# A change to a kernel

A Trainium2 kernel in raw Bass. Each change is traced through the code before it is run; then its result is given, and at the end why.

## The inputs

From the reference program:

~~~python
D_MODEL = 1024
BATCH = 1
SEQ = 1024
DEPTH = 1
D_MIX = D_MODEL
RWKV_HEAD = 64
RWKV_HEADS = 8
RWKV_WIDTH = RWKV_HEADS * RWKV_HEAD
DECAY_LORA = 64
ICLR_LORA = 64
GATE_LORA = 128
MLA_HEADS = 8
MLA_NOPE = 64
MLA_ROPE = 32
MLA_V = 64
MLA_WIDTH = MLA_HEADS * MLA_V
Q_LORA = 384
KV_LORA = 256
ROPE_BASE = 10000.0
ATTN_BLOCK = 128
D_FF = 4 * D_MODEL
ALPHA = (2 * DEPTH) ** 0.25
BETA = (8 * DEPTH) ** -0.25
LN_EPS = 1e-5
RMS_EPS = 1e-6
GN_EPS = 64e-5
RWKV_SPLITS = [RWKV_WIDTH, RWKV_WIDTH, RWKV_WIDTH, DECAY_LORA, ICLR_LORA, GATE_LORA]
MLA_SPLITS = [Q_LORA, KV_LORA, MLA_ROPE]
RWKV_COLS = sum(RWKV_SPLITS)
MLA_COLS = sum(MLA_SPLITS)
IN_COLS = RWKV_COLS + MLA_COLS
kernel_name = "hymba_rwkv7_mla_deepnorm_layer"
_drawn_inputs = setup_inputs
def setup_inputs(seed: int = 0) -> dict:
    key = jax.random.key(seed)
    ks = jax.random.split(key, 26)
    f32 = jnp.float32
    nrm = lambda k, shape, s: jax.random.normal(k, shape, f32) * s
    L = DEPTH
    x = jax.random.normal(ks[0], (BATCH, SEQ, D_MODEL), f32)
    offset = jax.random.randint(ks[1], (BATCH, 1), 0, 4096, dtype=jnp.int32)
    positions = (offset + jnp.arange(SEQ, dtype=jnp.int32)[None, :]).astype(jnp.int32)
    return {
        "x": x,
        "positions": positions,
        "w_in": nrm(ks[2], (L, D_MODEL, IN_COLS), D_MODEL ** -0.5),
        "shift_mu": jax.random.uniform(ks[3], (L, RWKV_COLS), f32),
        "decay_w0": jax.random.uniform(ks[4], (L, RWKV_WIDTH), f32, -5.0, 1.0),
        "decay_w2": nrm(ks[5], (L, DECAY_LORA, RWKV_WIDTH), 0.1),
        "iclr_a0": nrm(ks[6], (L, RWKV_WIDTH), 0.5),
        "iclr_a2": nrm(ks[7], (L, ICLR_LORA, RWKV_WIDTH), 0.1),
        "gate_g2": nrm(ks[8], (L, GATE_LORA, RWKV_WIDTH), GATE_LORA ** -0.5),
        "k_k": 0.85 + nrm(ks[9], (L, RWKV_WIDTH), 0.05),
        "k_a": 1.0 + nrm(ks[10], (L, RWKV_WIDTH), 0.05),
        "r_k": nrm(ks[11], (L, RWKV_HEADS, RWKV_HEAD), 0.1),
        "lnx_g": 1.0 + nrm(ks[12], (L, RWKV_WIDTH), 0.1),
        "lnx_b": nrm(ks[13], (L, RWKV_WIDTH), 0.01),
        "q_norm_g": 1.0 + nrm(ks[14], (L, Q_LORA), 0.1),
        "w_uq": nrm(ks[15], (L, Q_LORA, MLA_HEADS * (MLA_NOPE + MLA_ROPE)), Q_LORA ** -0.5),
        "kv_norm_g": 1.0 + nrm(ks[16], (L, KV_LORA), 0.1),
        "w_ukv": nrm(ks[17], (L, KV_LORA, MLA_HEADS * (MLA_NOPE + MLA_V)), KV_LORA ** -0.5),
        "w_out": nrm(ks[18], (L, D_MIX, D_MODEL), BETA * D_MIX ** -0.5),
        "ln1_g": 1.0 + nrm(ks[19], (L, D_MODEL), 0.1),
        "ln1_b": nrm(ks[20], (L, D_MODEL), 0.01),
        "w_ffn1": nrm(ks[21], (L, D_MODEL, D_FF), D_MODEL ** -0.5),
        "w_ffn2": nrm(ks[22], (L, D_FF, D_MODEL), BETA * D_FF ** -0.5),
        "ln2_g": 1.0 + nrm(ks[23], (L, D_MODEL), 0.1),
        "ln2_b": nrm(ks[24], (L, D_MODEL), 0.01),
    }
def setup_inputs(seed=0):
    import zlib
    import numpy as np
    out = dict(_drawn_inputs(seed))
    spreads = {}
    factors = {'decay_w2': 5.632,
     'k_k': 61.592,
     'k_a': 17.667,
     'lnx_g': 8.275,
     'lnx_b': 64.0,
     'q_norm_g': 8.0,
     'kv_norm_g': 7.917,
     'ln1_b': 5.671,
     'ln2_b': 5.711}
    for name, (base, spread) in spreads.items():
        noise = np.random.default_rng([zlib.crc32(name.encode()), seed]).standard_normal(out[name].shape)
        drawn = base * np.exp(spread * noise) if base else spread * noise
        out[name] = __import__('jax').numpy.asarray(drawn.astype(out[name].dtype))
    for name, factor in factors.items():
        out[name] = (out[name] * factor).astype(out[name].dtype)
    return out
~~~

## The kernel

This version passes the check below. Parts that the changes do not touch are left out, as marked.

~~~python
from contextlib import ExitStack
import numpy as np
import concourse.bass as bass
from concourse import mybir
ALU = mybir.AluOpType
ACT = mybir.ActivationFunctionType
F32 = mybir.dt.float32
F32R = mybir.dt.float32r
I32 = mybir.dt.int32
AX_X = mybir.AxisListType.X
P = 128
D = 1024
S = 1024
# ... lines 14 to 16 left out
NH = 8
HD = 64
# ... lines 19 to 21 left out
QL, KVL = 384, 256
QLT, KVLT = QL // P, KVL // P
# ... lines 24 to 28 left out
CH = 64
NC_ = S // CH
# ... lines 31 to 42 left out
C_KVG = C_QG + QLT
# ... lines 44 to 73 left out
def sems(nc, ctx, *names):
    return [ctx.enter_context(nc.semaphore(n)) for n in names]
def project3(nc, outs, w_hi, w_lo, r_hi, r_lo, tiles):
    for kt in range(tiles):
        for n, (w, r) in enumerate(((w_hi, r_hi), (w_hi, r_lo), (w_lo, r_hi))):
            for b, out in enumerate(outs):
                last = nc.tensor.matmul(out, w[:, kt, :], r(kt, b), start=kt == 0 and n == 0,
                                        stop=kt == tiles - 1 and n == 2)
# ... lines 82 to 86 left out
def clear_released(nc):
    numbers = sorted(nc.released_uncleared_semaphores)
# ... lines 89 to 96 left out
        last = nc.tensor.matmul(out[:, c, tt, :], square[:, tt * P:(tt + 1) * P], ones_block[:, 0:P:HD],
                                start=True, stop=True)
# ... lines 99 to 104 left out
def up_product(nc, outs, w, i, lat_hi, lat_lo, tiles):
    cut = slice(i * P, (i + 1) * P)
    for n, c in enumerate(tiles):
        for m, (ww, r) in enumerate(((w[1], lat_hi), (w[1], lat_lo), (w[2], lat_hi))):
            lhs = ww[:, n, :, :].rearrange("p h d -> p (h d)")[:, cut]
            for b, out in enumerate(outs):
                last = nc.tensor.matmul(out, lhs, r[c][:, b * HALF:(b + 1) * HALF], start=n == 0 and m == 0,
                                        stop=n == len(tiles) - 1 and m == 2)
    return last
def input_projection(nc, mem, k, t, x, w_in, positions):
# ... lines 115 to 120 left out
    hT, cols, ident, ps = k.hT, k.cols, k.ident, k.ps
# ... lines 122 to 126 left out
    k.w_rot = up_weights(mem, "w_rot", 70, 73, [P, QLT, NH, ROPE])
    k.w_key = up_weights(mem, "w_key", 26, 34, [P, KVLT, NH, HD])
    k.w_val = up_weights(mem, "w_val", 86, 82, [P, KVLT, NH, HD])
    k.w_nope_raw = mem.at("w_nope_raw", 76, [P, QLT, NH, HD])
    k.lat_hi = [mem.at(f"latent_hi{c}", kb, [P, S], F32R) for c, kb in enumerate((38, 42, 46, 50, 114))]
    k.lat_lo = [mem.at(f"latent_lo{c}", kb, [P, S], F32R) for c, kb in enumerate((94, 98, 102, 14, 18))]
# ... lines 133 to 138 left out
    square = mem.at("latent_square", 14, [P, QLT, S])
# ... lines 140 to 145 left out
    logw = mem.at("logw", 22, [P, NC_, CH])
    wide = mem.at("norm_wide", 22, [P, S])
    low = mem.at("low_keys", 22, [P, NC_, CH])
    beta = [mem.at(f"beta_tile{j}", kb, [P, NC_, CH]) for j, kb in enumerate((26, 82))]
    kk = mem.at("kk_tile", 30, [P, NC_, CH])
    rate = mem.at("rate", 34, [P, S])
    undecay = mem.at("undecay_tile", 34, [P, NC_, CH])
    cum = mem.at("cum_tile", 74, [P, NC_, CH])
    decay = mem.at("decay_tile", 78, [P, NC_, CH])
# ... lines 155 to 159 left out
    LATENTS = ((T_CQ, QLT, C_QG, QL), (T_CKV, KVLT, C_KVG, KVL))
# ... lines 161 to 177 left out
    with ExitStack() as ctx:
# ... lines 179 to 205 left out
        def _(sp):
# ... lines 207 to 226 left out
            def later_weights():
# ... lines 228 to 239 left out
                for c in range(QLT):
# ... lines 241 to 288 left out
            sp.wait_ge(nope_in, 16 * QLT)
        @block.tensor
        def _(pe):
            mm = nc.tensor.matmul
# ... lines 293 to 308 left out
            def first_half(j, b, kts):
                pe.wait_ge(w_split[j], 1)
                for kt in kts:
                    pe.wait_ge(xlo_done, max(KT + 6, KT + kt + 1) if b else kt + 1)
                    for i, (w, r) in enumerate(((w_hi, x_hi), (w_hi, x_lo), (w_lo, x_hi))):
                        last = mm(ps[:, 2 * j + b, :], w[j][:, kt, :], r[:, kt, b * HALF:(b + 1) * HALF],
# ... lines 315 to 324 left out
            def slab(n, j, at=None, between=None):
                pe.wait_ge(w_split[j], n + 1)
                for kt in range(KT):
                    if kt == at:
                        between()
                    for i, (w, r) in enumerate(((w_hi, x_hi), (w_hi, x_lo), (w_lo, x_hi))):
                        for b in range(2):
                            last = mm(ps[:, 2 * j + b, :], w[j][:, kt, :], r[:, kt, b * HALF:(b + 1) * HALF],
                                      start=kt == 0 and i == 0, stop=kt == KT - 1 and i == 2)
                last.then_inc(slab_mm[j], 1)
            def latent_sums():
                pe.wait_ge(init, 1)
                for n in range(2):
                    pe.wait_ge(summed, n + 1)
                    for b in range(2):
                        last = mm(ps[:, 4 + 2 * n + b, :], ones[:], square[:, n, b * HALF:(b + 1) * HALF],
# ... lines 341 to 350 left out
            def lora(c):
# ... lines 352 to 361 left out
                for b in range(2):
                    for i, (bank, done) in enumerate(((Z, z_mm), (A_, a_mm))):
                        last = mm(ps[:, bank + b, :], w_lora[own[i], i, c * P:(c + 1) * P],
# ... lines 365 to 371 left out
            def low_products(c):
# ... lines 373 to 375 left out
                for m in range(NC_):
                    for rows in own:
                        last = mm(flat(X)[rows, m * CH:(m + 1) * CH], beta[c % 2][rows, m, :], kk[rows, m, :],
                                  start=True, stop=True)
                last.then_inc(low_mm, 1)
            for n in range(TRIPS):
# ... lines 382 to 388 left out
                elif n == 6:
# ... lines 390 to 402 left out
                elif n:
                    slab(n, 1)
            pe.wait_ge(latents_lo, QLT + KVLT)
            for done, (w, at, tiles) in enumerate(((k.w_rot, Z, range(QLT)), (k.w_key, A_, range(QLT, QLT + KVLT)))):
# ... lines 407 to 411 left out
                up_product(nc, (ps[:, at, :], ps[:, at + 1, :]), w, 0, k.lat_hi, k.lat_lo, tiles)
        @block.scalar
        def _(act):
# ... lines 415 to 430 left out
            def key_squares(c):
# ... lines 432 to 434 left out
                if c == 2:
                    act.wait_ge(latents_lo, QLT + KVLT)
# ... lines 437 to 441 left out
            def round_latents(cs):
                for c in cs:
                    act.wait_ge(normed, c + 1)
                    A(k.lat_hi[c][:], hT[:, T_CQ + c, :], ACT.Copy).then_inc(latents_hi, 1)
            def rates(c):
                act.wait_ge(z_mm, c + 1)
                if c == 0:
                    act.wait_ge(normed, QLT)
# ... lines 450 to 480 left out
            for n, (tile0, tiles, _, _) in enumerate(LATENTS):
# ... lines 482 to 485 left out
                A(square[:, n:n + tiles, :], hT[:, tile0:tile0 + tiles, :], ACT.Square).then_inc(squared, 1)
# ... lines 487 to 496 left out
            round_latents(range(QLT))
# ... lines 498 to 505 left out
            round_latents(range(QLT, QLT + KVLT))
# ... lines 507 to 525 left out
            act.wait_ge(up_in, 16 * (QLT + KVLT))
# ... lines 527 to 533 left out
        def _(dve):
# ... lines 535 to 573 left out
            def add_squares():
                for j in range(2):
                    dve.wait_ge(h_mixed[j], 3)
                for n, (_, tiles, _, _) in enumerate(LATENTS):
                    dve.wait_ge(squared, n + 1)
                    for c in range(1, tiles):
# ... lines 580 to 582 left out
                        if c < tiles - 1:
# ... lines 584 to 596 left out
            def normalise(n):
                step.wait()
                tile0, tiles, gain, _ = LATENTS[n]
                for c in range(tiles):
# ... lines 601 to 603 left out
            def latent_rest(cs):
                for c in cs:
                    dve.wait_ge(latents_hi, c + 1)
                    V.tensor_tensor(k.lat_lo[c][:], hT[:, T_CQ + c, :], k.lat_hi[c][:].bitcast(F32), ALU.subtract)\
# ... lines 608 to 624 left out
            def keys(c):
                dve.wait_ge(spread, c + 1)
                dve.wait_ge(key_rate, c + 1)
                if c == 0:
                    dve.wait_ge(normed, QLT + KVLT)
# ... lines 630 to 641 left out
            def mask_low(c):
# ... lines 643 to 647 left out
                strict = chunk_mask[:, 0:CH].rearrange("p (o n) -> p o n", o=1).to_broadcast([P, NC_, CH])
# ... lines 649 to 687 left out
            pair(5, lambda: (keys(0), latent_rest(range(QLT))),
                 lambda: (decay_keys(0), latent_rest(range(QLT, QLT + KVLT)), key_norm(1), decay_sum(1)))
# ... lines 690 to 713 left out
def mla(nc, mem, k, t):
    input_projection(nc, mem, k, t, *k.layer_in)
    hT, ident, ones, ps = k.hT, k.ident, k.ones, k.ps
    ym_hi, ym_lo = k.ym_hi, k.ym_lo
    lat_hi, lat_lo = k.lat_hi, k.lat_lo
    SETS = 3
# ... lines 720 to 725 left out
    w_nope = (k.w_nope_raw, mem.at("w_nope_hi", 197, [P, QLT, NH, HD], F32R),
              mem.at("w_nope_lo", 106, [P, QLT, NH, HD], F32R))
# ... lines 728 to 754 left out
    tops = mem.at("row_max_parts", 3.25, [P, 2, TT])
    top_r = mem.at("neg_row_max_r", 3.125, [P, TT], F32R)
    zeros = mem.at("zeros", 112, [P, HALF])
    own_hi = mem.at("own_hi", 197, [P, HALF], F32R)
    dram = lambda name, shape: nc.dram_tensor(name, shape, F32, kind="Internal").ap()
    nope_d, rope_d, key_d = ([dram(f"{n}_d{j}", [NH * rows, S]) for j in range(2)]
                             for n, rows in (("nope", HD), ("rope", ROPE), ("kn", HD)))
    clear_parts = [rows[a:min(a + P, rows.shape[0]), :]
                   for rows in (x.rearrange("(a d) -> a d", d=HALF) for x in (k.inv_d, k.inv_t_d))
                   for a in range(0, rows.shape[0], P)]
    A, O = (0, 1), (6, 7)
    T = ((2, 3), (4, 5))
    PAIRS = ((4, 5), (6, 7), (2, 3))
    flat = lambda pair, rows=slice(0, P): ps[rows, pair[0]:pair[0] + 2, :].rearrange("p b n -> p (b n)")
    lo64, hi64, pe32, sw32 = slice(0, 64), slice(64, 128), slice(64, 96), slice(96, 128)
    ONE = slice(96, 97)
# ... lines 771 to 777 stand in the diff
    BANKS = dict(TAKES)
# ... lines 779 to 789 stand in the diff
        j, _ = STAGE[name]
        rows = ROPE if kind == "rope" else HD
        first = HD if kind == "rope" else 0
        heads = range(P // rows * i, P // rows * (i + 1))
        out = []
        for src, sets_, far in ((stage_hi[j], k_hi if kind == "key" else q_hi, 0),
                                (stage_lo[j], k_lo if kind == "key" else q_lo, 1)):
            for a, h in enumerate(heads):
                if h < SETS:
                    out.append((sets_[h][first:first + rows, :], src[rows * a:rows * a + rows, :]))
            left = [a for a, h in enumerate(heads) if h >= SETS]
            if left:
                dst = {"nope": nope_d, "rope": rope_d, "key": key_d}[kind][far]
                at = rows * heads[left[0]]
                n = rows * len(left)
                out.append((dst[at:at + n, :], src[P - n:P, :]))
        return out
    def moved(name):
        j, n = STAGE[name]
        return 16 * sum(len(pieces(x)) - 2 * (i in (1, 2)) for i, x in enumerate(STAGED[:n + 1]) if STAGE[x][0] == j)
# ... lines 810 to 813 left out
    def nth(what, b):
        names = [name for name, _ in TAKES]
        return sum(b in banks for _, banks in TAKES[:names.index(what)])
    with ExitStack() as ctx:
# ... lines 818 to 823 left out
        made = sems(nc, ctx, "b_made0", "b_made1", "b_made2")
        late_made, rot_out, turn_in, turned, rot_sum, staged_hi, staged_lo, values_taken = sems(
# ... lines 826 to 838 left out
        def _(sp):
# ... lines 840 to 853 left out
            def leaves(name):
                stage_leaves(name, pieces, stage_out[STAGE[name][0]])
            def load(h):
                z = h % SETS
                for name in (("nope", h // 2), ("key", h // 2), ("rope", h // 4)):
# ... lines 859 to 862 left out
                                     (q[z][HD:HD + ROPE, :], rope_d[n][ROPE * h:ROPE * (h + 1), :]),
                                     (kk[z][0:HD, :], key_d[n][HD * h:HD * (h + 1), :])):
                        sp.dma_start(dst.bitcast(F32), src).then_inc(set_in[z], 16)
            turn(0)
            sp.dma_start(causal[:], t["causal"]).then_inc(causal_in, 16)
            leaves(STAGED[0])
            for name in STAGED[1:3]:
                stage_leaves(name, first_pieces, head0_in)
            for name in STAGED[1:3]:
                stage_leaves(name, other_pieces, stage_out[STAGE[name][0]])
            turn(1)
            for name in STAGED[3:5]:
                leaves(name)
            sp.wait_ge(zeroed, 1)
            for part in clear_parts:
                sp.dma_start(part, zeros[0:part.shape[0], :]).then_inc(zeros_out, 16)
            sp.wait_ge(values_taken, RT)
            for c in range(NB):
                sp.dma_start(solve[:, c, :, :], blocks(k.low_d, c)).then_inc(solve_in, 16)
            for h in range(NH - 1):
                if h + 1 in LATE:
                    leaves(LATE[h + 1])
                if h == 1:
                    leaves(("rope", 1))
                if h + SETS < NH:
                    load(h + SETS)
                if h == 4:
                    for j in range(2):
                        sp.wait_ge(stage_out[j], moved(STAGED[len(STAGED) - 2 + j]))
                    sp.wait_ge(late_made, len(LATE))
                    for dst, src in ((hT[:, T_K:T_K + RT, :], k.key_d), (hT[:, T_R:T_R + RT, :], k.r_d),
                                     (k.kk_all[:], k.kk_d)):
                        sp.dma_start(dst, src).then_inc(reloaded, 16)
                    for p in range(2):
                        own = slice(64 * p, 64 * p + 64)
                        sp.dma_start(k.own_merge[own, :, :], t["merge"][own, :, own]).then_inc(small_in, 16)
                        sp.dma_start(k.eye[own, :], t["ident"][own, own]).then_inc(small_in, 16)
                    sp.dma_start(k.mask[:], t["chunk_mask"]).then_inc(small_in, 16)
# ... lines 901 to 919 left out
                if h == 2:
                    sp.wait_ge(zeros_out, 16 * len(clear_parts))
                    sp.wait_ge(late_made, len(LATE))
                sp.wait_ge(y_split, 2 * h + 2)
                for b in range(2):
                    for dst, src in ((ym_hi, k.att_hi), (ym_lo, k.att_lo)):
                        sp.dma_start(dst[rows, h // 2, halves[b]].bitcast(F32), src[64 * b:64 * b + 64, :].bitcast(F32))\
# ... lines 927 to 932 left out
        def _(pe):
            mm = nc.tensor.matmul
            def left(name):
                kind, i = name
                if kind == "value":
                    pe.wait_ge(values_taken, i + 1)
                elif kind == "rot":
                    pe.wait_ge(rot_out, i + 1)
                else:
                    pe.wait_ge(staged_lo, STAGE[name][1] + 1)
            def claim(name):
                at = FRONT.index(name)
                if at >= 3:
                    left(FRONT[at - 3])
                return PAIRS[PLACE[name][0]]
# ... lines 948 to 953 stand in the diff
                return up_product(nc, [ps[:, b, :] for b in banks], k.w_key, i, lat_hi, lat_lo, range(QLT, QLT + KVLT))
            def values(i, banks):
                for b in range(2):
                    at = slice((2 * i + b) * P, (2 * i + b + 1) * P)
                    for c in range(KVLT):
                        for n, (r, w) in enumerate(((lat_hi, w_val[1]), (lat_lo, w_val[1]), (lat_hi, w_val[2]))):
                            last = mm(ps[:, banks[b], :], r[QLT + c][:, at],
                                      w[:, c, :, :].rearrange("p h d -> p (h d)"),
                                      start=c == 0 and n == 0, stop=c == KVLT - 1 and n == 2)
                return last
            PRODUCT = {"nope": queries, "rot": rotary, "key": keys_of, "value": values}
            def front(name):
                PRODUCT[name[0]](name[1], claim(name)).then_inc(made[PLACE[name][0]], 1)
            def rows_out(h):
                for b in range(2):
                    pe.wait_ge(a_free[b], FREES[b] * h)
                    pe.wait_ge(row_ready[b], h)
            def late_item(h):
                rows_out(h)
                PRODUCT[LATE[h][0]](LATE[h][1], A).then_inc(late_made, 1)
# ... lines 974 to 976 left out
            def set_ready(h):
                if h == 0:
                    pe.wait_ge(stage_out[0], moved(STAGED[0]))
                    pe.wait_ge(head0_in, 64)
                elif h < SETS:
                    for name in (("nope", h // 2), ("key", h // 2), ("rope", 0)):
# ... lines 983 to 985 left out
            def s_item(h, qt):
                z = h % SETS
                if qt == S_ORDER[0]:
                    set_ready(h)
                    if h in LATE:
                        pe.wait_ge(staged_lo, STAGE[LATE[h]][1] + 1)
                    elif h:
                        rows_out(h)
                q = q_hi[z][0:96, qt * P:(qt + 1) * P]
                for n, b in enumerate(BANKS[qt]):
# ... lines 996 to 999 left out
                    last = mm(ps[:, b, 0:width], q, k_hi[z][0:96, keys], start=True, stop=not diag)
                    if diag:
                        last = mm(ps[:, b, width - P:width], causal_r[:], ident_r[:], start=False, stop=True)
                    last.then_inc(item[b], 1)
            def m_item(h):
                for b in range(2):
# ... lines 1006 to 1008 left out
                    for n in range(4):
                        last = mm(ps[0:1, b, n * P:(n + 1) * P], top_r[:, 4 * b + n:4 * b + n + 1], ident_r[:],
                                  start=True, stop=True)
                    last.then_inc(item[b], 1)
            def st(h, kt):
# ... lines 1014 to 1017 left out
                    for b in range(2):
                        pe.wait_ge(row_ready[b], h + 1)
                for b in range(2):
                    lo = max(kt * P, b * HALF)
                    if lo >= (b + 1) * HALF:
                        continue
                    out = ps[:, T[g][b], lo - b * HALF:HALF]
                    q = slice(lo, (b + 1) * HALF)
                    keys = slice(kt * P, (kt + 1) * P)
                    diag = lo == kt * P
                    for n, (kk, qq) in enumerate(((k_hi, q_hi), (k_hi, q_lo), (k_lo, q_hi))):
                        last = mm(out, kk[z][0:97, keys], qq[z][0:97, q], start=n == 0, stop=n == 2 and not diag)
                    if diag:
                        last = mm(out[:, 0:P], ident_r[:], causal_r[:], start=False, stop=True)
                last.then_inc(st_ready, 1)
            def pv(h, kt):
# ... lines 1034 to 1039 stand in the diff
                    if lo >= (b + 1) * HALF:
                        continue
                    last = mm(ps[:, O[b], lo - b * HALF:HALF], pair[:, 64 * (h % 2):64 * (h % 2) + P],
                              probs[kt % 3][:, lo:(b + 1) * HALF], start=kt == 0, stop=kt == (3, 7)[b])
                last.then_inc(pv_done, 1)
            def sweep(h, more):
                turns = LATE_TURNS if h + 1 in LATE else TURNS
                def turn(what):
                    if what is None or not more:
                        return
                    if what == "late":
                        late_item(h + 1)
                    elif what == "m":
                        m_item(h + 1)
                    else:
                        s_item(h + 1, what)
                for kt in range(TT):
                    st(h, kt)
                    turn(turns.get(kt, (None, None))[0])
                    if kt >= 1:
                        pv(h, kt - 1)
                    turn(turns.get(kt, (None, None))[1])
                pv(h, TT - 1)
            for name in FRONT[EARLY:8]:
                front(name)
            pe.wait_ge(causal_rr, 2)
            pe.wait_ge(key_ready, 1)
            pe.wait_ge(consts_set, 1)
            for qts, name in (((7, 6), FRONT[8]), ((5, 4), FRONT[9]), ((3, 2, 1, 0), None)):
                for qt in qts:
# ... lines 1070 to 1078 stand in the diff
        @block.scalar
        def _(act):
            A_ = nc.scalar.activation
            def stage_free(name):
                j, n = STAGE[name]
                if n >= 2:
                    act.wait_ge(stage_out[j], moved(STAGED[n - 2]))
                if n in (3, 4):
                    act.wait_ge(head0_in, 64)
                return j
            def stage_product(name):
                pair, n = PLACE[name]
                j = stage_free(name)
                if made_by(name):
                    act.wait_ge(made[pair], made_by(name))
# ... lines 1094 to 1100 stand in the diff
                act.wait_ge(rot_sum, i + 1)
                A_(stage_hi[j][:], rope_a[:], ACT.Copy).then_inc(staged_hi, 1)
            def rotary_out(i):
                pair, n = PLACE[("rot", i)]
                if made_by(("rot", i)):
                    act.wait_ge(made[pair], made_by(("rot", i)))
                if i:
                    act.wait_ge(turn_in, P * i)
                    act.wait_ge(rot_sum, i)
                A_(rot_raw[:], flat(PAIRS[pair]), ACT.Copy).then_inc(rot_out, 1)
            def values_out(i):
                pair, n = PLACE[("value", i)]
                act.wait_ge(made[pair], made_by(("value", i)))
                for b in range(2):
                    last = A_(v_all[:, 2 * i + b, :, 0:3:2, :],
                              ps[:, PAIRS[pair][b], :].rearrange("p (i a d) -> p i a d", a=2, d=HD), ACT.Copy)
# ... lines 1117 to 1120 left out
            def sweep(h, more):
                late = h + 1 in LATE
# ... lines 1123 to 1148 left out
                    A_(k.att_sum[64 * b:64 * b + 64, :], ps[s_rows, O[b], :], ACT.Copy)
                for b in range(2):
                    last = A_(k.att_v[64 * b:64 * b + 64, :], ps[v_rows, O[b], :], ACT.Copy)
                last.then_inc(o_read, 1)
            rotary_out(0)
            for i, table in enumerate((cos4, sin4)):
                act.dma_start(table[:], k.trig_d[i]).then_inc(turns_in, 16)
            A_(w_nope[1][:], w_nope[0][:], ACT.Copy).then_inc(nope_hi, 1)
            stage_product(("key", 0))
            values_out(0)
            values_out(1)
            stage_product(("nope", 0))
            stage_rope(0)
            values_out(2)
            rotary_out(1)
            values_out(3)
# ... lines 1165 to 1170 stand in the diff
        def _(dve):
            step = k.dve_steps.on(dve)
            V = nc.vector
            def rotate(i):
                dve.wait_ge(turns_in, 32)
                dve.wait_ge(rot_out, i + 1)
                V.tensor_tensor(rope_a[:], rot_raw[:], cos4[:], ALU.mult).then_inc(turned, 1)
                dve.wait_ge(turn_in, P * (i + 1))
                V.tensor_tensor(rope_b[:], rope_b[:], sin4[:], ALU.mult).then_inc(turned, 1)
                dve.wait_ge(turned, 2 * i + 2)
                V.tensor_tensor(rope_a[:], rope_a[:], rope_b[:], ALU.add).then_inc(rot_sum, 1)
            def rest(name, banks=None):
                j, n = STAGE[name]
                dve.wait_ge(staged_hi, n + 1)
                src = rope_a[:] if name[0] == "rope" else flat(banks or PAIRS[PLACE[name][0]])
                V.tensor_tensor(stage_lo[j][:], src, stage_hi[j][:].bitcast(F32), ALU.subtract).then_inc(staged_lo, 1)
# ... lines 1187 to 1192 left out
            def max_row(h, between=None):
# ... lines 1194 to 1198 left out
                if between:
                    rest(between)
# ... lines 1201 to 1209 left out
            V.tensor_tensor(w_nope[2][:], w_nope[0][:], w_nope[1][:].bitcast(F32), ALU.subtract).then_inc(nope_split, 1)
            rest(("key", 0))
            step.wait()
            for z in range(SETS):
                last = V.tensor_tensor(k_lo[z][pe32, :], k.key_rot[pe32, :], k_hi[z][pe32, :].bitcast(F32), ALU.subtract)
            last.then_inc(key_ready, 1)
            rotate(0)
            rest(("nope", 0))
            rest(("rope", 0))
            dve.wait_ge(causal_in, 16)
            V.tensor_copy(causal_r[:], causal[:]).then_inc(causal_rr, 1)
            V.tensor_copy(ident_r[:], ident[:]).then_inc(causal_rr, 1)
            step.mark(V.memset(tops[:], NEG))
            step.wait()
            maxima(0, (7, 6))
            maxima(0, (5, 4))
            rest(("nope", 1))
# ... lines 1227 to 1232 stand in the diff
                for qts, n in (((7, 6), 0), ((5,), 1), ((4,), 2), ((3, 2), 3), ((1, 0), None)):
                    maxima(h + 1, qts)
                    if h == 1 and n == 1:
                        rest(("rope", 1))
                    if h and n is not None:
                        invert(h - 1, n)
                max_row(h + 1)
            for n in range(4):
                invert(NH - 2, n)
            def own_leaves():
                rows, tile = lo64, RT - 1
                dve.wait_ge(inverted, 4 * (NH - 1))
                dve.wait_ge(y_split, 2 * (NH - 2))
                step.mark(V.tensor_tensor(k.att_out[:], k.att_v[:], k.att_sum[:], ALU.mult))
                dve.wait_ge(zeros_out, 16 * len(clear_parts))
# ... lines 1248 to 1251 left out
                for b in range(2):
                    src = slice(64 * b, 64 * b + 64)
                    V.tensor_copy(ym_hi[rows, tile, halves[b]], k.att_out[src, :])
                    V.tensor_tensor(ym_lo[rows, tile, halves[b]], k.att_out[src, :], own_hi[src, :].bitcast(F32), ALU.subtract)
# ... lines 1256 to 1260 left out
        def _(pool):
# ... lines 1262 to 1283 left out
            pool.wait_ge(staged_hi, STAGE[("rope", 0)][1] + 1)
            pool.wait_ge(staged_lo, STAGE[("rope", 0)][1] + 1)
# ... lines 1286 to 1291 left out
            def solve_steps(js):
                for j in js:
# ... lines 1294 to 1298 left out
                    rest = solve[:, :, 0:j, j + 1:SB]
                    step.mark(G.tensor_tensor(rest, rest, part, ALU.add))
                    step.wait()
            for h in range(NH - 2):
# ... lines 1303 to 1308 left out
                if h == 4:
# ... lines 1310 to 1312 left out
                    pool.wait_ge(late_made, len(LATE))
# ... lines 1314 to 1321 left out
        last = nc.tensor.transpose(outs[tt // 4][:, at:at + P], wide[:, tt * P:(tt + 1) * P], ident[:])
    return last
SB = 32
NB = RT * 16 // SB
def matrices(x):
    return x.rearrange("(c m p r j) -> c m p r j", c=RT, m=NC_, p=2, j=CH)[:, :, :, 0:CH, :]
def rwkv_inputs(nc, mem, k, t):
    k.later, k.w_out = t["gate_g2"], t["w_out"]
def rwkv_chunks(nc, mem, k):
    ident, ps = k.ident, k.ps
# ... lines 1332 to 1349 left out
    inv_t, inv, low_t = ([first] + new(name, tile, copies=2)
                         for first, name in zip(k.first_tiles, ("inverse_t", "inverse", "low_t")))
# ... lines 1352 to 1355 left out
    prod = new("product", tile)
# ... lines 1357 to 1364 left out
    B_SA, B_RY, B_T1, B_X, B_KS, B_B, B_BKT, B_V = range(8)
# ... lines 1366 to 1369 left out
    with ExitStack() as ctx:
        exps, kd_ready, rd_ready, scores_mm, tr_done, sc_ready, tok_ready = sems(
            nc, ctx, "d_exps", "d_kd_ready", "d_rd_ready", "d_scores_mm", "d_tr_done", "d_sc_ready", "d_tok_ready")
        t1_mm, t1_out, xt_mm, xt_up = sems(nc, ctx, "d_t1_mm", "d_t1_out", "d_xt_mm", "d_xt_up")
# ... lines 1374 to 1376 left out
        base_in = sems(nc, ctx, "d_base_in0", "d_base_in1", "d_base_in2")
# ... lines 1378 to 1382 left out
        def _(sp):
# ... lines 1384 to 1387 left out
            for m in range(1, NC_):
# ... lines 1389 to 1394 left out
                for x, dst in ((k.inv_t_d, inv_t), (k.inv_d, inv), (k.low_d, low_t)):
                    for p in range(2):
                        sp.dma_start(dst[m % 3][own[p], :, :], matrices(x)[:, m, p].rearrange("c r j -> r c j"))\
                            .then_inc(base_in[m % 3], 16)
# ... lines 1399 to 1404 left out
        def _(pe):
            mm = nc.tensor.matmul
            def rhs_step(n):
# ... lines 1408 to 1413 left out
                for c in range(RT):
                    for p in range(2):
                        mm(ps[own[p], B_RY, cols(c)], ks[q][own[p], c, A_, :], v_tok[q][own[p], c, :],
                           start=True, stop=False)
                    for p in range(2):
                        last = mm(ps[own[p], B_RY, cols(c)], kk_all[own[p], c, now(n)], state[q][own[p], c, :],
                                  start=False, stop=True)
                last.then_inc(rhs_mm, 1)
            def sa_step(n):
                pe.wait_ge(rhs_ready, n + 1)
                pe.wait_ge(xt_up, n + 1)
                for c in range(RT):
                    for p in range(2):
                        last = mm(ps[own[p], B_SA, cols(c)], inv_t[n % 3][own[p], c, :], rhs[own[p], c, :],
                                  start=True, stop=True)
                last.then_inc(sa_mm, 1)
            def state_step(n):
# ... lines 1431 to 1433 left out
                for c in range(RT):
                    for p in range(2):
                        mm(ps[own[p], B_SA, cols(c)], bk_tok[q][own[p], K, c, :], v_tok[q][own[p], c, :],
                           start=True, stop=False)
                    for p in range(2):
                        last = mm(ps[own[p], B_SA, cols(c)], bk_tok[q][own[p], B, c, :], u[own[p], c, :],
                                  start=False, stop=True)
                last.then_inc(s_mm, 1)
            def y_step(n):
                q, a = n % 2, n % 3
                for c in range(RT):
                    for p in range(2):
                        mm(ps[own[p], B_RY, cols(Y0 + c)], state[q][own[p], c, :], rd[a][own[p], c, :],
                           start=True, stop=False)
                    for p in range(2):
                        mm(ps[own[p], B_RY, cols(Y0 + c)], v_tok[q][own[p], c, :], ks[q][own[p], c, R, :],
                           start=False, stop=False)
                    for p in range(2):
                        last = mm(ps[own[p], B_RY, cols(Y0 + c)], u[own[p], c, :], bs[q][own[p], c, :],
                                  start=False, stop=True)
                last.then_inc(y_mm, 1)
            def scores_step(m):
# ... lines 1456 to 1460 left out
                for c in range(RT):
                    for p in range(2):
                        mm(ps[own[p], B_KS, cols(2 * c + A_)], kd[q][own[p], c, :], kk_all[own[p], c, now(m)],
                           start=True, stop=True)
                    for p in range(2):
                        mm(ps[own[p], B_KS, cols(2 * c + R)], kd[q][own[p], c, :], rd[a][own[p], c, :],
                           start=True, stop=True)
                    for p in range(2):
                        last = mm(ps[own[p], B_B, cols(c)], beta[own[p], c, now(m)], rd[a][own[p], c, :],
                                  start=True, stop=True)
                last.then_inc(scores_mm, 1)
            def transposes(m):
# ... lines 1473 to 1478 left out
                for c in range(RT):
                    for p in range(2):
                        mm(ps[own[p], B_BKT, cols(B * RT + c)], beta[own[p], c, now(m)], k.eye[own[p], :],
                           start=True, stop=True)
                    for p in range(2):
                        mm(ps[own[p], B_BKT, cols(K * RT + c)], kd[q][own[p], c, :], k.eye[own[p], :],
                           start=True, stop=True)
                if m == 0:
                    pe.wait_ge(centred, 1)
                if m % 4 == 0:
                    pe.wait_ge(v_in[m // 4], 16)
                for c in range(RT):
                    for p in range(2):
                        last = mm(ps[own[p], B_V, cols(c)], hT[own[p], T_V + c, now(m)], centre[own[p], :],
                                  start=True, stop=True)
                last.then_inc(tr_done, 1)
            def product(bank, lhsT, rhs_of, at=0):
                for c in range(RT):
                    for p in range(2):
# ... lines 1498 to 1514 stand in the diff
                        pe.wait_ge(xt_up, m)
                    product(B_X, prod, inv_t[z]).then_inc(xt_mm, 1)
                    if m:
                        transposes(m)
                if chain:
                    state_step(n)
                    y_step(n)
            product(B_T1, low_t[0], inv[0]).then_inc(t1_mm, 1)
            scores_step(0)
            transposes(0)
            for m in range(NC_ + 1):
                stage(m, m > 0, m < NC_)
        @block.scalar
        def _(act):
            A = nc.scalar.activation
# ... lines 1530 to 1535 left out
            def product_out(n):
                act.wait_ge(t1_mm, n + 1)
                if n >= 1:
                    act.wait_ge(xt_mm, n)
                A(prod[:], view(B_T1), ACT.Copy).then_inc(t1_out, 1)
            def u_step(n):
                act.wait_ge(sa_mm, n + 1)
                if n >= 1:
                    act.wait_ge(y_mm, n)
                A(u[:], view(B_SA), ACT.Copy).then_inc(sa_ready, 1)
            def y_leave(n):
                act.wait_ge(y_mm, n + 1)
                A(y_all[:, :, now(n)], view(B_RY, at=Y0), ACT.Copy).then_inc(y_out, 1)
            def tokens_step(m):
                act.wait_ge(tr_done, m + 1)
                if m >= 2:
                    act.wait_ge(y_mm, m - 1)
                A(v_tok[m % 2][:], view(B_V), ACT.Copy).then_inc(v_ready, 1)
                A(bk_tok[m % 2][:].rearrange("p a c n -> p (a c) n"), view(B_BKT, 2 * RT), ACT.Copy)\
                    .then_inc(tok_ready, 1)
            A(k.att_sum[own[0], :], ps[own[0], B_BKT, :], ACT.Copy).then_inc(sums_left, 1)
            A(k.att_v[own[0], :], ps[own[1], B_BKT, :], ACT.Copy).then_inc(values_left, 1)
# ... lines 1558 to 1569 stand in the diff
                    y_leave(m - 1)
        @block.vector
        def _(dve):
            V = nc.vector
            step = k.dve_steps.on(dve)
            def r_step(m):
                if m >= 3:
                    dve.wait_ge(y_mm, m - 2)
                dve.wait_ge(exps, m)
                V.tensor_tensor(rd[m % 3][:], hT[:, T_R:T_R + RT, now(m)], decay[m % 3][:], ALU.mult)\
                    .then_inc(rd_ready, 1)
            def rhs_out(n):
                dve.wait_ge(rhs_mm, n + 1)
                if n >= 1:
                    dve.wait_ge(sa_mm, n)
                V.tensor_copy(rhs[:], view(B_RY)).then_inc(rhs_ready, 1)
# ... lines 1586 to 1612 left out
            def last_head_split(n):
# ... lines 1614 to 1617 left out
                elif n == 1:
# ... lines 1619 to 1631 left out
            for m in range(NC_ + 1):
                if m:
                    rhs_out(m - 1)
                if 0 < m < NC_:
                    mask_step(m)
                if m < NC_:
# ... lines 1638 to 1641 left out
                if m < NC_ - 1:
# ... lines 1643 to 1648 left out
        def _(pool):
            G = nc.gpsimd
            for m in range(1, NC_):
# ... lines 1652 to 1666 left out
def mix_ffn(nc, mem, k, t, out):
    ps, x1, ident = k.ps, k.x1, k.ident
# ... lines 1669 to 1723 left out
    def pieces(tag, *spec):
        made, where = [], {}
        for i, (names, raw, hi, lo) in enumerate(spec):
# ... lines 1727 to 1729 left out
            made.append((raw, mem.at(f"w{tag}_{i}_hi", hi, shape, F32R), mem.at(f"w{tag}_{i}_lo", lo, shape, F32R)))
            where.update({n: (i, j) for j, n in enumerate(names)})
        return made, where
# ... lines 1733 to 1743 left out
    def raw_of(u, name):
        made, where = wset(u)
        i, j = where[name]
        return made[i][0][:, j, :]
# ... lines 1748 to 1756 left out
    nth = lambda u, name: 7 * (u - PLAIN) + ORDER.index(name)
# ... lines 1758 to 1763 left out
    def hidden(u, name):
        if u < PLAIN and name[0] == "h":
            return first_relu[RELU[u, name]]
        return hid[("h11", "h12", "h21", "h22")[S_NAMES.index(name)]] if u == 0 else hid[name]
# ... lines 1768 to 1798 left out
    banks = lambda b, n: ps[:, b:b + n, :]
    with ExitStack() as ctx:
# ... lines 1801 to 1943 left out
        def _(pe):
# ... lines 1945 to 2017 left out
            def one(u, name, kt):
                made, where = wset(u)
                i, j = where[STILL[name]]
                _, a_hi, a_lo = made[i]
# ... lines 2022 to 2113 left out
            for u in range(PLAIN, NU):
                for name in ORDER:
# ... lines 2116 to 2118 left out
                    elif 4 <= n < 8:
                        pe.wait_ge(relu0, n + 1)
                    elif n >= 8:
# ... lines 2122 to 2155 left out
        def _(act):
# ... lines 2157 to 2164 left out
            def squares(h, c):
# ... lines 2166 to 2168 left out
                elif h:
# ... lines 2170 to 2238 left out
            def high_t(n, kt):
                made = {1: t1_made, 2: t2_made, 3: t3_made, 4: t4_made}[n]
                src = {1: b12_raw[:, kt, :], 2: xt_raw[:, kt, :], 3: t3_raw[:, kt, :], 4: xt_raw[:, HK + kt, :]}[n]
                dst = x_hi[:, kt, HI] if n == 1 else t_hi[n][:, kt, :]
                act.wait_ge(made, kt + 1)
# ... lines 2244 to 2274 left out
            def high2(q):
# ... lines 2276 to 2279 left out
                if i in COMBINED:
                    act.wait_ge(combined, COMBINED.index(i) * NP + p + 1)
# ... lines 2282 to 2306 left out
            def root2(tt):
                act.wait_ge(var2, LAST_TILES.index(tt) + 1)
                A(sd2[:, tt:tt + 1], mean_var2[:, tt, 1:2], ACT.Sqrt, bias=eps[:]).then_inc(root2_done, 1)
            def keep(i):
                dst = (p1_all, p5_all)[i]
                act.wait_ge(step_mm, NP * (i + 1))
                for h in range(2):
                    A(dst[:, 2 * h:2 * h + 2, :], banks(PAIR_BANK[i][h], 2), COPY).then_inc(copied2, 1)
# ... lines 2315 to 2325 left out
        def _(dve):
# ... lines 2327 to 2447 left out
            def low_t(n, kt):
# ... lines 2449 to 2456 left out
            for n in (3, 1, 2):
                for kt in range(HK):
                    low_t(n, kt)
# ... lines 2460 to 2470 left out
            for kt in range(HK):
                low_t(4, kt)
# ... lines 2473 to 2530 left out
            def read(i):
                dve.wait_ge(step_mm, NP * (i + 1))
                bank = PAIR_BANK[i % 2]
                if i == 2:
                    dve.wait_ge(copied2, 2)
                    for h in range(2):
                        V.tensor_tensor(u2_all[:, 2 * h:2 * h + 2, :], banks(bank[h], 2), p1_all[:, 2 * h:2 * h + 2, :], ALU.add)\
                            .then_inc(read2, 1)
                elif i == 3:
                    dve.wait_ge(read2, 2)
                    for h in range(2):
                        V.tensor_tensor(u3_all[h][:], banks(bank[h], 2), u2_all[:, 2 * h:2 * h + 2, :], ALU.add).then_inc(read2, 1)
                    dve.wait_ge(x_back, 16 * TT)
                elif i == 4:
                    dve.wait_ge(based, 6)
                    for h in range(2):
                        at = xo[:, 4 + 2 * h:6 + 2 * h, LO]
                        V.tensor_tensor(at, banks(bank[h], 2), at, ALU.add).then_inc(read2, 1)
                else:
                    for h in range(2):
                        at = xo[:, 2 * h:2 * h + 2, HI]
                        V.scalar_tensor_tensor(at, at, ALPHA, banks(bank[h], 2), ALU.mult, ALU.add).then_inc(read2, 1)
# ... lines 2553 to 2565 left out
            def finish(tt, cuts):
                dve.wait_ge(root2_done, LAST_TILES.index(tt) + 1)
# ... lines 2568 to 2575 left out
            for q in range(2, STEPS):
# ... lines 2577 to 2580 left out
                if q in BASE_AT:
                    base(BASE_AT.index(q))
                if q in STATS_AT:
                    tt = LAST_TILES[STATS_AT.index(q)]
# ... lines 2585 to 2589 left out
                if q - 2 in STATS_AT:
                    finish(LAST_TILES[STATS_AT.index(q - 2)], (slice(0, D),))
# ... lines 2592 to 2602 left out
        def _(pool):
            G = nc.gpsimd
            step = k.pool_steps.on(pool)
            def sums(u):
# ... lines 2607 to 2610 left out
                elif u == 3:
# ... lines 2612 to 2692 left out
def build(nc, t, out, debug=None):
# ... lines 2694 to 2728 left out
    with ExitStack() as ctx:
        k.dve_steps, k.pool_steps = (Steps(s) for s in sems(nc, ctx, "dve_steps", "pool_steps"))
        k.ps = ctx.enter_context(nc.psum_tensor("banks", [P, 8, HALF], F32))
# ... lines 2732 to 2739 left out
def lay_out(i):
# ... lines 2741 to 2744 left out
    last = np.concatenate([np.zeros((D, HD), np.float32), pe, pe[:, swap]], axis=1)
    w_in = np.concatenate([main, last], axis=1)
    w_in = w_in.reshape(KT, P, SLABS, P).transpose(2, 1, 0, 3)
    w_uq = i["w_uq"][0].reshape(QLT, P, NH, HD + ROPE)
# ... lines 2749 to 2764 left out
    merge = np.stack([m for mm in merge for m in (mm, mm.T)], axis=1).astype(np.int32)
# ... lines 2766 to 2789 left out
~~~

## The check

Each version is built for the chip and then run in the instruction-level simulator with its race detector on. The run must end, and the outputs must be finite and agree with the reference within bounds. A version can fail by a data race, a semaphore race, a deadlock, NaN or inf, wrong values, a read of memory that it has not written, or a refusal by the build. The simulator fills memory that was never written with NaN and refuses most reads of bytes that still belong to an earlier tile.

## Change 1, to the kernel above

~~~diff
--- before.py
+++ after.py
@@ -771,7 +771,8 @@
     halves = [slice(b * HALF, (b + 1) * HALF) for b in range(2)]
     SOLVE_FROM = (SB - 2, 20, 15, 10, 0)
     S_ORDER = list(range(TT - 1, -1, -1))
-    LATE = {1: ("nope", 2), 2: ("key", 2), 3: ("nope", 3), 4: ("key", 3)}
+    LATE = {2: ("key", 2), 3: ("nope", 3), 4: ("key", 3)}
+    late_nth = lambda h: sorted(LATE).index(h) + 1
     TURNS = {0: (7, 6), 1: (5, 4), 2: (3, 2), 3: (1, 0), 4: (None, "m")}
     LATE_TURNS = {0: ("late", None), 1: (None, 7), 2: (6, 5), 3: (4, 3), 4: (2, 1), 5: (0, None), 6: (None, "m")}
     TAKES = [(qt, (0, 1) if qt >= TT // 2 else ((TT - 1 - qt) % 2,)) for qt in S_ORDER] + [("m", (0, 1))]
@@ -779,11 +780,11 @@
     USES = [sum(b in banks for _, banks in TAKES) for b in range(2)]
     FREES = [n - 1 for n in USES]
     FRONT = (("rot", 0), ("key", 0), ("value", 0), ("value", 1), ("nope", 0), ("value", 2), ("rot", 1), ("value", 3),
-             ("nope", 1), ("key", 1))
+             ("nope", 1), ("key", 1), ("nope", 2))
     EARLY = 2
     PLACE = {name: (n % 3, n // 3) for n, name in enumerate(FRONT)}
     made_by = lambda name: PLACE[name][1] + (PLACE[name][0] >= EARLY)
-    STAGED = (("key", 0), ("nope", 0), ("rope", 0), ("nope", 1), ("key", 1), LATE[1], LATE[2], ("rope", 1), LATE[3], LATE[4])
+    STAGED = (("key", 0), ("nope", 0), ("rope", 0), ("nope", 1), ("key", 1), ("nope", 2), LATE[2], ("rope", 1), LATE[3], LATE[4])
     STAGE = {name: (n % 2, n) for n, name in enumerate(STAGED)}
     def pieces(name):
         kind, i = name
@@ -948,6 +949,13 @@
             def queries(i, banks):
                 pe.wait_ge(nope_split, 1)
                 return up_product(nc, [ps[:, b, :] for b in banks], w_nope, i, lat_hi, lat_lo, range(QLT))
+            def queries_part(i, banks, tiles):
+                for c in tiles:
+                    for n, (w, r) in enumerate(((w_nope[1], lat_hi), (w_nope[1], lat_lo), (w_nope[2], lat_hi))):
+                        for b in range(2):
+                            last = mm(ps[:, banks[b], :], w[:, c, 2 * i:2 * i + 2, :].rearrange("p h d -> p (h d)"),
+                                      r[c][:, halves[b]], start=c == 0 and n == 0, stop=c == QLT - 1 and n == 2)
+                return last
             def rotary(i, banks):
                 return up_product(nc, [ps[:, b, :] for b in banks], k.w_rot, i, lat_hi, lat_lo, range(QLT))
             def keys_of(i, banks):
@@ -1034,6 +1042,8 @@
                 pe.wait_ge(exp_done, TT * h + kt + 1)
                 if kt == 0 and h:
                     pe.wait_ge(o_read, h)
+                elif kt == 0:
+                    left(FRONT[-1])
                 pair = v_all[:, kt, h // 2, :, :].rearrange("p a d -> p (a d)")
                 for b in range(2):
                     lo = max(kt * P, b * HALF)
@@ -1070,9 +1080,12 @@
                     s_item(0, qt)
                 if name:
                     front(name)
+            last_name = FRONT[-1]
+            queries_part(last_name[1], claim(last_name), range(QLT - 1))
             m_item(0)
+            queries_part(last_name[1], PAIRS[PLACE[last_name][0]], range(QLT - 1, QLT)).then_inc(made[PLACE[last_name][0]], 1)
             pe.wait_ge(ones_set, 1)
-            for name in FRONT[-3:]:
+            for name in FRONT[-3:-1]:
                 left(name)
             for h in range(NH):
                 sweep(h, h < NH - 1)
@@ -1094,7 +1107,7 @@
                 A_(stage_hi[j][:], flat(PAIRS[pair]), ACT.Copy).then_inc(staged_hi, 1)
             def stage_late(h):
                 j = stage_free(LATE[h])
-                act.wait_ge(late_made, h)
+                act.wait_ge(late_made, late_nth(h))
                 A_(stage_hi[j][:], flat(A), ACT.Copy).then_inc(staged_hi, 1)
             def stage_rope(i):
                 j = stage_free(("rope", i))
@@ -1165,6 +1178,7 @@
             stage_product(("nope", 1))
             stage_product(("key", 1))
             row(0)
+            stage_product(FRONT[-1])
             for h in range(NH):
                 sweep(h, h < NH - 1)
         @block.vector
@@ -1227,6 +1241,7 @@
             maxima(0, (3, 2))
             maxima(0, (1, 0))
             max_row(0, ("key", 1))
+            rest(FRONT[-1])
             for h in range(NH - 1):
                 if h + 1 in LATE:
                     rest(LATE[h + 1], A)
@@ -1498,17 +1513,22 @@
                         last = mm(ps[own[p], bank, cols(at + c)], lhsT[own[p], c, :], rhs_of[own[p], c, :],
                                   start=True, stop=True)
                 return last
+            def first_product(m):
+                z = m % 3
+                pe.wait_ge(base_in[z], 96 * (m // 3 + (z > 0)))
+                product(B_T1, low_t[z], inv[z]).then_inc(t1_mm, 1)
             def stage(m, chain, ahead):
                 n, z = m - 1, m % 3
-                if ahead and m:
-                    pe.wait_ge(base_in[z], 96 * (m // 3 + (z > 0)))
-                    product(B_T1, low_t[z], inv[z]).then_inc(t1_mm, 1)
+                if ahead and m > 1:
+                    first_product(m)
                 if chain:
                     rhs_step(n)
                 if ahead and m:
                     scores_step(m)
                 if chain:
                     sa_step(n)
+                if m == 1:
+                    first_product(m)
                 if ahead:
                     pe.wait_ge(t1_out, m + 1)
                     if m >= 1:
@@ -1558,12 +1578,14 @@
             product_out(0)
             tokens_step(0)
             for m in range(NC_ + 1):
-                if 0 < m < NC_:
+                if 1 < m < NC_:
                     product_out(m)
                 if m < NC_ - 1:
                     exp_step(m + 1)
                 if m:
                     u_step(m - 1)
+                if m == 1:
+                    product_out(m)
                 if 0 < m < NC_:
                     tokens_step(m)
                 if m:
~~~

### Trace

1. Hunks in order:
 - `LATE` loses key 1; `late_nth` is new.
 - `FRONT` gains `("nope", 2)` at index 10. `STAGED[5]` becomes the literal `("nope", 2)`, the same value as before.
 - `queries_part` is a new product in two pieces (PSUM pair from `PLACE`, weights `w_nope`, latents).
 - `pv` waits `left(FRONT[-1])` at h=0, kt=0.
 - The PE prologue puts the two pieces around `m_item(0)`, increments `made[...]`, and the `left` loop shrinks to `FRONT[-3:-1]`.
 - `stage_late` waits `late_nth(h)`.
 - ACT gains `stage_product(FRONT[-1])` after `row(0)`; DVE gains `rest(FRONT[-1])` after `max_row(0, ...)`.
 - In `rwkv_chunks`, the m=1 product into `B_T1` moves after `sa_step(0)`, and ACT's `product_out(1)` moves after `u_step(0)`.

2. Placement of the new product. Index 10 gives `PLACE = (1, 3)`, so the pair is `PAIRS[1] = (6, 7)`. `claim` calls `left(FRONT[7])`, which is value 3, and so waits `values_taken >= 4`. Earlier users of that pair are key 0, nope 0 and value 3, the last two claimed in turn. The pair is free when the first piece starts.

3. Is the split accumulation sound? The first piece does c = 0, 1, with `start=c == 0 and n == 0` once per bank. `m_item(0)` then writes banks 0 and 1 with `start=True, stop=True`. The last piece does c = 2 and stops at n = 2. The Trainium skill's PSUM page says a first matmul clears written-bits only in its own 2 KiB bank and quadrants, so banks 6 and 7 keep theirs. The slice `2 * i:2 * i + 2` over heads is columns 256 to 383 for i=2, the same as `cut` in `up_product`. `nope_split` was waited on by PE at nope 0. Closed.

4. Count on `made[1]`: nope 0 gives 1, value 3 gives 2, the last piece gives 3. `made_by(("nope", 2))` is 3 + 0 = 3. It agrees.

5. Stage counts. `STAGE[("nope", 2)] = (1, 5)`. ACT's order is key 0, nope 0, rope 0, nope 1, key 1, nope 2, so `staged_hi` reaches 6 there. DVE's `rest` waits `staged_hi >= 6`, after key 1 inside `max_row`, and `staged_lo` becomes 6. `stage_free` for n=5 waits `stage_out[1] >= moved(("nope", 1))`, and nope 1 is stored by `for name in STAGED[3:5]: leaves(name)`. The n=5 staging can go ahead.

6. Can banks 6 and 7 be overwritten too early? The first other writer is `pv(0, 0)` through `O = (6, 7)`. It waits `left(FRONT[-1])`, which is `staged_lo >= 6`, after both the ACT read and the DVE read. Pairs 2 and 0 are covered by `left` of `FRONT[8]` and `FRONT[9]`. Closed.

7. `late_made`. Late items now run for heads 2, 3, 4, giving 1, 2, 3. `late_nth` gives 1, 2, 3, and the other waits use `len(LATE)`, now 3. For head 1, `s_item(1, 7)` takes `elif h: rows_out(h)`, which the late item used to do. Closed.

8. Who moves nope 2 out of `stage_hi[1]` and `stage_lo[1]`? In the kernel above, `LATE[1]` left through the SP loop: at h=0, `if h + 1 in LATE: leaves(LATE[h + 1])`. After the change 1 is not in `LATE`, so h=0 issues nothing there. The other printed calls are `leaves(STAGED[0])`, `STAGED[1:3]` in two parts, `STAGED[3:5]` (nope 1 and key 1), and `leaves(("rope", 1))` at h=1. The loop then gives key 2 at h=1, nope 3 at h=2, key 3 at h=3. `STAGED[3:5]` stops before index 5, and no hunk touches the SP block. Could an unprinted line send it? Such a line would be unchanged, and would have sent the same product a second time in the passing kernel, breaking the exact counts of `moved`. No leave for nope 2 remains.

9. What waits for that leave? `moved(("nope", 2))` sums the odd stages n = 1, 3, 5:
 - nope 0 has heads 0 and 1 directly, two pieces per source, 4 in all, less 2 for `i in (1, 2)`: 2.
 - nope 1 has head 2 directly and head 3 to DRAM: 4.
 - nope 2 has heads 4 and 5, both at or above `SETS`, one piece per source: 2.
 The sum is 8 pieces, or 128. Issued before rope 1 are only 2 + 4 pieces, so `stage_out[1]` stops at 96.

10. Follow the consumer. Rope 1 has n=7, and `stage_rope(1)` begins with `stage_free(("rope", 1))`, which waits `stage_out[1] >= moved(STAGED[5])`, that is 128. The only remaining increments on `stage_out[1]` come from rope 1 and key 3 (n=9), which sit behind it in the same stage. ACT's call is in left-out sweep lines, but DVE's printed `if h == 1 and n == 1: rest(("rope", 1))` needs `staged_hi >= 8`, so ACT must stage rope 1 to make progress. It blocks at 96 against 128.

11. The circle: ACT stands in `stage_free`, DVE stands in `rest(("rope", 1))`, and SP's `leaves(("rope", 1))` needs the rope 1 stage that neither fills. The load of head 4 likewise reads `nope_d` rows that were never written; its wait lines are partly left out. SP at h=4 also waits `stage_out[1] >= moved(STAGED[9])`, unreachable by 32. Every schedule stops.

12. Is there an earlier fault before that stop? Stage buffer 1 is not overwritten, since ACT blocks before writing rope 1. Heads 0 to 3 use nope 0 and nope 1, both stored. Nothing earlier appears.

13. The later phase, briefly. PE at m=1 runs `sa_step(0)`, then `first_product(1)`, then waits `t1_out >= 2`. ACT runs `u_step(0)` on `sa_mm >= 1`, then `product_out(1)` on `t1_mm >= 2` and `xt_mm >= 1`. Both orders agree. Bank 2 was released by the `t1_out >= 1` wait in stage 0. This reordering closes without a cycle.

14. Weighing. The new accumulation, the bank hand-over and the reordered product all close. The removed key of `LATE` also took away the SP leave of nope 2, and `stage_out[1]` stays 32 short of a count that rope 1's staging must meet. The forecast is a hang in the attention phase, around the sweep of head 1, before the heads that would read the missing rows.

Verdict before the run: it deadlocks (chance of passing: 4 in 100).

### Result

The version deadlocked.

~~~text
DeadlockException: Deadlock detected!
simulate(): machine quiescent with 53 timeline(s) still parked — deadlock:
  core 0 I-2411: parked on SemWait { wait: SyncWait { sync_type: semaphore, id: 225, ant_name: Some("b_y_split"), wait_mode: sem_ge_imm, wait_value: Some(2), wait_reg: None }, receive_overhead_ns: 0 }
  core 0 I-2930: parked on SemWait { wait: SyncWait { sync_type: semaphore, id: 216, ant_name: Some("b_a_free0"), wait_mode: sem_ge_imm, wait_value: Some(16), wait_reg: None }, receive_overhead_ns: 29 }
~~~

## Trying a fix

Steps 8 to 11 found it: b_a_free0 at 16 is s_item(2, 3), 6 * 2 + 4, held behind DVE's rest(("rope", 1)); b_y_split at 2 is SP's head-0 wait. The repair restores nope 2's leave in its old place, after the solve loads.

~~~diff
--- before.py
+++ after.py
@@ -881,4 +881,5 @@
             for c in range(NB):
                 sp.dma_start(solve[:, c, :, :], blocks(k.low_d, c)).then_inc(solve_in, 16)
+            leaves(FRONT[-1])
             for h in range(NH - 1):
                 if h + 1 in LATE:
~~~

The leave adds 2 pieces, so stage_out[1] reaches 128 before rope 1 is staged, and the nope_d rows exist before head 4 loads. SP's order equals that of the passing kernel. The new increments follow stage_free's wait for 96, so waits for 96 stay safe. The remaining risk is a fault hidden by the hang, in the left-out sweep lines or the reordered chunk phase; the traced counts there agree. Chance of passing: 85 in 100.

The patched version passed the check.

The run confirms that the missing leave caused the hang and that nothing behind it fails the check; no chip run was made. The patch cures the fault and gives up no part of the change. Extending `STAGED[3:5]` to `STAGED[3:6]` is another place, untested. The tie of 16 to `s_item(2, 3)` rests partly on a left-out wait line, so it is likely only. Neither printed message line shows the wait on `stage_out[1]`; the printed counts and the pass of the patch tie the hang to it. No run tested the `rwkv_chunks` hunks alone.

## Why change 1 failed

A wait for at least a count can pass only if enough increments to reach the count come from code that does not depend on the wait. `moved` takes its total from `STAGED`, while the SP calls are written out apart from it. Before the change, `LATE[1]` tied them together: the loop at h=0 sent the product that index 5 counted.

On a chip the same semaphore would never reach its count, so the run would hang there too (not run).

The trace in hindsight. The forecast was right. Steps 8 to 10 decided it, and their piece counts hold when recounted. Step 8 inferred that no unprinted line sends nope 2; the pass with one added leave supports that. Step 10 rested on left-out ACT sweep lines but got the stop from the printed DVE call. Step 11 places SP in `leaves(("rope", 1))`, which likely misplaces it: the printed wait that asks 2 of `b_y_split` is SP's at h=0, so SP had likely not reached that call of h=1. The patched version keeps the split product and the reordered `first_product`, so its pass bears out steps 3, 6 and 13 for the simulator.

To carry over. When an item is moved out of a table that several engines iterate, list every loop keyed on that table, including unchanged ones, and recount each semaphore whose expected total still includes the item.
